# A change to a kernel

A Trainium2 kernel in Tile. Each change is traced through the code before it is run; then its result is given, and at the end why.

## The inputs

From the reference program:

~~~python
D_MODEL = 1024
BATCH = 1
SEQ = 256
DEPTH = 2
EPS = 1e-6
HG_HEADS = 4
HG_HEAD_DIM = 128
HG_DIM = HG_HEADS * HG_HEAD_DIM
GLA_HEADS = 4
GLA_DK = 64
GLA_DV = 128
GLA_KDIM = GLA_HEADS * GLA_DK
GLA_VDIM = GLA_HEADS * GLA_DV
GLA_RANK = 16
GLA_TAU = 16.0
LA_CHUNK = 64
NSA_HEADS = 8
NSA_KV_GROUPS = 2
NSA_REP = NSA_HEADS // NSA_KV_GROUPS
NSA_DH = 64
NSA_DIM = NSA_HEADS * NSA_DH
NSA_KV_DIM = NSA_KV_GROUPS * NSA_DH
CMP_STRIDE = 16
CMP_BLK = 2 * CMP_STRIDE
CMP_HID = 128
SLC_BLK = 64
N_SEL = 16
WIN = 512
Q_BLOCK = 128
ROPE_THETA = 500000.0
ROT_DIM = NSA_DH // 4
N_BRANCH = 3
FF_DIM = ((8 * D_MODEL // 3 + 255) // 256) * 256
IN_SPLITS = (HG_DIM, HG_DIM, HG_DIM, HG_DIM,
             GLA_KDIM, GLA_KDIM, GLA_VDIM, GLA_RANK, GLA_VDIM,
             NSA_DIM, NSA_KV_DIM, NSA_KV_DIM, NSA_KV_DIM, NSA_KV_DIM, NSA_KV_DIM, NSA_KV_DIM,
             3 * NSA_HEADS,
             N_BRANCH * D_MODEL)
IN_COLS = sum(IN_SPLITS)
GRID_W = 64
CTX_LEN = 256
def setup_inputs(seed=0):
    out = dict(first_inputs(seed))
    for name, value in second_inputs(seed + 1).items():
        if name != "x":
            out[name + "_2"] = value
    return out
def setup_inputs(seed=0):
    import zlib
    import numpy as np
    out = dict(_drawn_inputs(seed))
    spreads = {}
    factors = {'hg_lb': 3.184,
     'hg_norm_g': 4.668,
     'gla_norm_g': 4.327,
     'cmp_pos_k': 8.0,
     'ctx_2': 3.136,
     'norm1_g_2': 5.924,
     'norm2_g_2': 4.432,
     'pool_b_2': 7.49,
     'pool_ls_2': 7.775,
     'attn_qg_2': 8.0,
     'attn_kg_2': 8.0,
     'moe_brg_2': 8.0,
     'moe_bre_2': 8.0}
    for name, (base, spread) in spreads.items():
        noise = np.random.default_rng([zlib.crc32(name.encode()), seed]).standard_normal(out[name].shape)
        drawn = base * np.exp(spread * noise) if base else spread * noise
        out[name] = __import__('jax').numpy.asarray(drawn.astype(out[name].dtype))
    for name, factor in factors.items():
        out[name] = (out[name] * factor).astype(out[name].dtype)
    return out
~~~

## The kernel

This version passes the check below. Parts that the changes do not touch are left out, as marked.

~~~python
import numpy as np
import concourse.bass as bass
import concourse.tile as tile
from concourse import mybir
from concourse.masks import make_identity
F32 = mybir.dt.float32
F32R = mybir.dt.float32r
BF = mybir.dt.bfloat16
I32 = mybir.dt.int32
AF = mybir.ActivationFunctionType
ALU = mybir.AluOpType
AX = mybir.AxisListType
PSUM = bass.MemoryType.PSUM
T = 256
D = 1024
KT = 8
FF = 2816
NEG = -float(2.0 ** 100)
EPS = 1e-6
C1 = 0.7978845608028654
def _cols():
    o = {}
    s = 0
    for n, w in (("hq", 512), ("hf", 512), ("hi", 512), ("hog", 512), ("gq", 256), ("gk", 256), ("gv", 512),
                 ("glr", 16), ("gog", 512), ("nq", 512), ("nkc", 128), ("nvc", 128), ("nks", 128), ("nvs", 128),
                 ("nkw", 128), ("nvw", 128), ("ngate", 24), ("mgate", 3072)):
        o[n] = np.arange(s, s + w)
        s += w
    return o
def _order():
    c = _cols()
    cat = np.concatenate
    nq = c["nq"].reshape(2, 4, 64).transpose(1, 0, 2).reshape(-1)
    fm = cat([c["nks"], c["nkw"], c["nkc"], c["nvc"], nq, c["hq"], c["hf"], c["gk"], c["gq"]])
    mg = c["mgate"].reshape(3, 4, 256).transpose(1, 0, 2).reshape(-1)
    ng = c["ngate"].reshape(2, 4, 3).transpose(1, 0, 2).reshape(-1)
    return cat([fm, mg]), cat([c["nvs"], c["nvw"]]), [ng, c["glr"]], [c["hi"], c["hog"], c["gv"], c["gog"]]
def _blocks(w):
    k, m = w.shape[0] // 128, w.shape[1] // 128
    b = w.reshape(k, 128, m, 128).transpose(1, 2, 0, 3).reshape(128, m * k // 16, 2048)
    return b.transpose(1, 0, 2)
def _kt(w):
    k, n = w.shape
    return w.reshape(k // 128, 128, n).transpose(1, 0, 2)
def _vec(v):
    return v.reshape(-1, 128).T
VOFF = {}
def _pack(inp):
# ... lines 49 to 59 left out
    def gu(l):
        w = np.stack([g["w_ffn_gate"][l].reshape(D, 22, 128), g["w_ffn_up"][l].reshape(D, 22, 128)], 2)
        return _blocks(w.reshape(D, 2 * FF))
# ... lines 63 to 66 left out
    def c1(w):
        return w.reshape(16, 128, 128).transpose(1, 0, 2).reshape(128, -1)
# ... lines 69 to 73 left out
    def add(name, a):
        nonlocal off
        VOFF[name] = off
        vs.append(a)
        off += a.shape[1]
# ... lines 79 to 89 left out
    for l in range(2):
# ... lines 91 to 93 left out
        add(f"rb_{l}", np.tile(np.concatenate([g["moe_brg_2"][l], g["moe_bre_2"][l]])[None], (128, 1)))
# ... lines 95 to 98 left out
    for nm in ("q", "k"):
        v = g[f"attn_{nm}g_2"][0]
        add(nm + "g", np.stack([np.tile(v, 2), np.tile(v[perm], 2)], 1))
# ... lines 102 to 119 left out
def _consts():
# ... lines 121 to 128 left out
    R = np.zeros((128, 128), f)
# ... lines 130 to 148 left out
    c["cqk"] = np.stack([np.tile(cm[i * 128:i * 128 + 128], (1, 2)) for i in range(2)], 1).reshape(128, 64)
# ... lines 150 to 166 left out
    R = np.zeros((128, 128), f)
# ... lines 168 to 186 left out
    c["iota"] = np.tile(np.arange(64, dtype=f)[None], (128, 1))
    c["tok"] = p.astype(f)[:, None]
    c["us"] = (p[:, None] < p[None]).astype(f)
    c["pr"] = np.tile(np.concatenate([np.arange(4, 0, -1), np.arange(16, 0, -1)]).astype(f)[None], (128, 1))
    c["e1"] = np.tile(np.arange(16, dtype=f)[None], (128, 1))
# ... lines 192 to 196 left out
    def cat(ks):
        off = {}
        s = 0
        for k in ks:
            off[k] = (s, c[k].shape[1])
            s += c[k].shape[1]
        return np.ascontiguousarray(np.concatenate([c[k] for k in ks], 1).astype(f)), off
# ... lines 204 to 208 left out
class Prog:
    def __init__(self, tc, a, out, ctx, dbg=None):
        self.tc, self.nc, self.a, self.out, self.dbg, self.ctx = tc, tc.nc, a, out, dbg, ctx
        P = lambda name, bufs, **k: ctx.enter_context(tc.tile_pool(name=name, bufs=bufs, **k))
        self.const = P("const", 1)
        self.stg = P("stg", 3)
# ... lines 215 to 224 left out
        self.wx, self.nsp = None, 0
        self.setup()
    def pools(self, ctx):
        return lambda name, bufs, **k: ctx.enter_context(self.tc.tile_pool(name=name, bufs=bufs, **k))
    def pools1(self, ctx):
        P = self.pools(ctx)
# ... lines 231 to 242 left out
        self.zb = self.c1.tile([128, 128], BF, name="zb")
        nc.vector.memset(self.zb, 0.0)
        self.rst = self.c1.tile([128, 512], BF, name="rst")
# ... lines 246 to 248 left out
        for k, (s, w) in a["_off"]["mk"].items():
            t = self.t1()[:, :w]
            nc.gpsimd.dma_start(t, a["mk"][:, s:s + w])
            self.mb[k] = self.c1.tile([128, w], BF, name=k + "b")
            nc.vector.tensor_copy(self.mb[k], t)
        self.lb = self.c1.tile([128, 3, 4], F32, name="lbt")
# ... lines 255 to 259 left out
        self.kcz = self.c1.tile([128, 2, 32], F32, name="kcz")
        nc.gpsimd.memset(self.kcz, 0.0)
        self.vc = self.c1.tile([64, 2, 65], F32, name="vc")
# ... lines 263 to 265 left out
        self.VSW = self.c1.tile([128, 2, 4, 65], F32, name="vsw")
        nc.gpsimd.memset(self.VSW[:, :, :, 64:65], 1.0)
        self.NMr = self.c1.tile([128, 256], F32R, name="nmr")
# ... lines 269 to 271 left out
    def consts(self, k, pool):
        t = pool.tile([128, self.a[k].shape[1]], F32, name="cst_" + k)
        self.nc.gpsimd.dma_start(t, self.a[k])
        return {n: t[:, s:s + w] for n, (s, w) in self.a["_off"][k].items()}
    def t4(self, dt=F32):
        return self.a4.tile([128, 4, 256], dt, tag="a4", name="a4")
    def t2(self, dt=F32):
        return self.a2.tile([128, 2, 256], dt, tag="a2", name="a2")
    def t1(self, dt=F32):
        return self.a1.tile([128, 256], dt, tag="a1", name="a1")
    def mm(self):
        return self.pmm.tile([128, 2, 256], F32, tag="mm", name="mm")
    def mx(self):
        return self.pmx.tile([128, 512], F32, tag="mx", name="mx")
    def small(self, shape, tag, dt=F32, bufs=None):
        return self.sm.tile(shape, dt, tag=tag, name=tag, **({"bufs": bufs} if bufs else {}))
    def dump(self, name, ap):
        if self.dbg is not None and name in self.dbg:
            self.nc.sync.dma_start(self.dbg[name], ap)
    def setup(self):
        nc, a = self.nc, self.a
        vec = self.const.tile([128, a["vec"].shape[1]], F32, name="vec")
        nc.gpsimd.dma_start(vec, a["vec"])
        self.v = lambda name, i, n=1: vec[:, VOFF[name] + i:VOFF[name] + i + n]
        self.idf = self.const.tile([128, 128], F32, name="idf")
        make_identity(nc, self.idf)
        self.idr = self.const.tile([128, 128], F32R, name="idr")
        nc.vector.tensor_copy(self.idr, self.idf)
        self.idb = self.const.tile([128, 128], BF, name="idb")
        nc.vector.tensor_copy(self.idb, self.idf)
        self.one = self.const.tile([128, 8, 2], F32, name="one")
# ... lines 303 to 306 left out
        self.MV = self.const.tile([128, 2, 48, 2], F32, name="MV")
        self.sc = self.const.tile([128, 8, 32], F32, name="sc")
# ... lines 309 to 315 left out
        self.onb = self.const.tile([128, 128], BF, name="onb")
        nc.vector.memset(self.onb, 1.0)
        self.usb = self.const.tile([128, 128], BF, name="usb")
# ... lines 319 to 321 left out
    def load(self, src, n=2048):
        t = self.stg.tile([128, 2048], F32, tag="stg", name="stg")
        if self.gate:
            self.nc.gpsimd.tensor_copy(t[:, :1], self.gate.pop())
        self.nc.sync.dma_start(t[:, :n], src)
        return t
    def load2(self, src):
        t = self.st2.tile([128, 1024], F32, tag="st2", name="st2")
        self.nc.gpsimd.dma_start(t, src)
        return t
    def split(self, t, n=1024):
        nc = self.nc
        self.nsp += 1
        if self.wx and self.nsp % 3 == 0:
            hi, lo = (self.wx.tile([128, 1024], F32R, tag=t, name=t) for t in ("xhi", "xlo"))
        else:
            hi = self.whp.tile([128, 1024], F32R, tag="whi", name="whi")
            lo = self.wlp.tile([128, 1024], F32R, tag="wlo", name="wlo")
        nc.scalar.activation(hi[:, :n], t, AF.Copy)
        nc.vector.tensor_sub(lo[:, :n], t, hi[:, :n])
        return hi, lo
    def stream(self, src):
        st = {"c": None, "h": None}
        def get(i):
            c, h, b = i // 16, i // 8, i % 8
            if st["c"] != c:
                st["c"], st["t"] = c, self.load(src[c])
            if st["h"] != h:
                o = (h % 2) * 1024
                st["h"], st["w"] = h, self.split(st["t"][:, o:o + 1024])
            return tuple(z[:, b * 128:b * 128 + 128] for z in st["w"])
        return get
    def halves(self, src, n):
        if self.early:
            yield from self.early.pop(0)
            return
        t = self.load(src, 2 * n)
        for h in range(2):
            yield self.split(t[:, h * n:h * n + n], n)
    def prod(self, out, get, i0, xs, first=True, last=True):
        nc = self.nc
        n = len(xs)
        for k, (xh, xl) in enumerate(xs):
            hi, lo = get(i0 + k)
            nc.tensor.matmul(out, hi, xh, start=first and k == 0, stop=False)
            nc.tensor.matmul(out, hi, xl, start=False, stop=False)
            nc.tensor.matmul(out, lo, xh, start=False, stop=last and k == n - 1)
    def split_act(self, src, hi, lo, scale=1.0):
        nc = self.nc
        nc.scalar.activation(hi, src, AF.Copy, scale=scale)
        if isinstance(scale, float) and scale == 1.0:
            nc.vector.tensor_sub(lo, src, hi)
        else:
            nc.vector.scalar_tensor_tensor(lo, src, scale, hi, op0=ALU.mult, op1=ALU.subtract)
    def rsqrt(self, v):
        nc = self.nc
# ... lines 378 to 383 left out
        for i in range(3):
            nc.vector.tensor_mul(t, y, y)
            nc.vector.scalar_tensor_tensor(t, t, -0.5, v, op0=ALU.mult, op1=ALU.mult)
            nc.vector.scalar_tensor_tensor(v if i == 2 else y, t, 1.5, y, op0=ALU.add, op1=ALU.mult)
        return v
    def rms(self, x, n=1):
        nc = self.nc
        ps = self.mx()[:, :2 * n].rearrange("p (n i) -> p n i", n=n)
# ... lines 392 to 404 left out
    def spread(self, r):
        pb = self.mx()[:, :256]
        for i in range(2):
            self.nc.tensor.matmul(pb[:, i * 128:i * 128 + 128], r[:, i:i + 1].to_broadcast([128, 128]), self.idf,
                                  start=True, stop=True)
        return pb
    def norm(self, x):
        v = self.small([128, 2], "nv")
        self.nc.vector.tensor_scalar(v, self.rms(x)[:, 0], EPS, None, op0=ALU.add)
        return self.spread(self.rsqrt(v))
    def norm_h(self, x, gname):
        nc = self.nc
        hh = self.hp.tile([128, KT, 256], F32R, tag="hh", name="hh")
        hl = self.hp.tile([128, KT, 256], F32R, tag="hl", name="hl")
# ... lines 419 to 425 left out
        self.r = self.rp.tile([128, 256], F32, tag="rr", name="rr")
        nc.scalar.copy(self.r, self.spread(v[:, 0]))
        return [(hh[:, k], hl[:, k]) for k in range(KT)]
    def bc(self, m, n):
        return m.rearrange("p (o t) -> p o t", o=1).to_broadcast([m.shape[0], n, m.shape[1]])
    def pair(self, get, i, h):
        ps = self.mm()
        for j in range(2):
            self.prod(ps[:, j], get, 8 * i + 8 * j, h)
        self.fill()
        return ps
    def fill(self):
        next(self.todo, None)
    def rows(self, hs, h, W, wide):
        nc = self.nc
        ps = [self.mm().rearrange("p a b -> p (a b)")[:, :W] for i in range(2)]
        for hf, (hi, lo) in enumerate(hs):
# ... lines 443 to 452 left out
    def values(self, l, c, h, half):
        hs = (z for q in range(2) for z in self.halves(self.a["w_tm"][l, 2 * c + q], 1024))
        V = self.a4.tile([128, 2, 512], F32, tag="a4", name="V")
        for i, ps in enumerate(self.rows(hs, h, 512, 2)):
            self.nc.scalar.activation(V[:, i], ps, AF.Copy, scale=self.rt[:, half, i:i + 1])
        return V
    def gates(self, l, c, h):
        nc = self.nc
        hs = (z for q in range(2) for z in self.halves(self.a["w_tm"][l, 2 * c + q], 1024))
        G = self.a4.tile([128, 2, 512], F32, tag="a4", name="G")
        for i, ps in enumerate(self.rows(hs, h, 512, 2)):
            nc.scalar.activation(G[:, i], ps, AF.Tanh, scale=self.rt[:, 1, i:i + 1])
            nc.vector.scalar_tensor_tensor(G[:, i], G[:, i], 1.0, ps, op0=ALU.add, op1=ALU.mult)
        return G
    def mixer(self, l, x):
# ... lines 468 to 470 left out
        qk = self.q8.tile([128, 8, 256], F32, tag="q8", name="qk")
# ... lines 472 to 474 left out
        Q = self.t4()
# ... lines 476 to 482 left out
        XF = self.t4()
        for c in range(2):
            nc.vector.tensor_mul(XF[:, 2 * c:2 * c + 2], self.pair(fm, 12 + 2 * c, h), self.bc(self.r, 2))
        P = self.hgrn(l, Q, XF)
        ps = self.rows(self.halves(a["w_nv"][l], 1024), h, 256, 4)
# ... lines 488 to 490 left out
        hi, lo = self.split(self.load(a["w_sm"][l], KT * 48)[:, :KT * 48], KT * 48)
        ps = self.mm()[:48, 0]
        for k, (xh, xl) in enumerate(h):
# ... lines 494 to 497 left out
        gz = self.q8.tile([64, 256], F32, tag="gz", name="gz")
# ... lines 499 to 501 left out
        V = self.values(l, 0, h, 1)
        G = self.gates(l, 1, h)
# ... lines 504 to 508 left out
        P = self.gla(l, q, k, gz, att[1])
        V = self.values(l, 2, h, 0)
        G = self.gates(l, 3, h)
# ... lines 512 to 516 left out
        def gates(mp):
            for b in range(3):
                t = self.mg.tile([128, 2, 256], F32, tag="mg", name="mg")
                nc.vector.tensor_mul(t, self.pair(fm, 20 + 6 * mp + 2 * b, h), self.bc(self.r, 2))
                nc.scalar.activation(t, t, AF.Tanh, scale=0.5)
                gate[mp, b] = t
        def branch(mp):
# ... lines 524 to 533 left out
            m = self.a4.tile([128, 2, 2, 256], F32R, tag="a4", name="m")
# ... lines 535 to 548 left out
    def level(self, q, k, b, B, nt, scale=1.0):
        nc = self.nc
        H = B // 2
# ... lines 552 to 567 left out
    def cross(self, q, k, b, nt, scale=1.0):
        nc = self.nc
        e = self.t2()
        qe = e.rearrange("p a b -> p (a b)")[:, :nt * 128].rearrange("p (n b) -> p n b", b=128)
        nc.scalar.activation(qe, b[:, :nt, 128:], AF.Exp, scale=scale)
        nc.vector.tensor_mul(qe, qe, q[:, :nt, 128:])
        e = self.t2()
        ke = e.rearrange("p a b -> p (a b)")[:, :nt * 128].rearrange("p (n b) -> p n b", b=128)
        nc.vector.tensor_sub(ke, b[:, :nt, 127:128].to_broadcast([128, nt, 128]), b[:, :nt, :128])
        nc.scalar.activation(ke, ke, AF.Exp, scale=scale)
        nc.vector.tensor_mul(ke, ke, k[:, :nt, :128])
        return qe, ke
    def diag(self, q, k, b, B, nt, tile, scale=1.0):
# ... lines 581 to 583 left out
        X, E = tile(), tile()
# ... lines 585 to 588 left out
        nc.scalar.activation(E, X, AF.Exp, scale=scale)
        nc.scalar.activation(X, X, AF.Exp, scale=-scale)
# ... lines 591 to 593 left out
    def logsig(self, E):
        nc = self.nc
        nc.scalar.activation(E, E, AF.Exp, scale=-1.0)
        nc.scalar.activation(E, E, AF.Ln, bias=1.0)
    def hgrn(self, l, Q, X):
        nc = self.nc
        E = self.t4()
        LF = self.t4()
        K = self.t4()
        nc.scalar.activation(E, X, AF.Abs)
        nc.vector.tensor_scalar(LF, X, 0.0, None, op0=ALU.min)
# ... lines 605 to 623 left out
        P1 = self.mg.tile([128, 4, 128], F32, tag="mg", name="P1")
# ... lines 625 to 644 left out
        ps = self.mx().rearrange("p (h t) -> p h t", h=4)
# ... lines 646 to 649 left out
    def gla(self, l, q, k, gz, nf):
        nc, a = self.nc, self.a
        ps = self.mx().rearrange("p (j t) -> p j t", j=2)
        E = self.t2()
        LF = self.t2()
# ... lines 655 to 668 left out
        P1 = self.mg.tile([128, 4, 128], F32, tag="mg", name="P1")
        PP = P0.rearrange("p (j r) t -> p j r t", r=2)
# ... lines 671 to 684 left out
    def lin_out(self, l, P, V, G, gname):
# ... lines 686 to 712 left out
        for c in range(2):
            pt = self.mx().rearrange("p (h t) -> p h t", h=2)
            y = self.a4.tile([128, 2, 2, 256], F32R, tag="a4", name="y")
# ... lines 716 to 723 left out
    def nsa_keys(self, l, qk):
        nc, a = self.nc, self.a
        cw1 = []
        for i in range(4):
            w = self.a4.tile([128, 1024], F32, tag="a4", name="cw1")
# ... lines 729 to 768 left out
        xg, u = self.t1()[:, :128], self.t1()[:, :128]
# ... lines 770 to 774 left out
        nc.vector.scalar_tensor_tensor(xg, u, 1.0, xg, op0=ALU.add, op1=ALU.mult)
# ... lines 776 to 790 left out
        MX = self.small([128, 2, 8, 3], "mxt")
# ... lines 792 to 819 left out
    def nsa_rows(self, l, att, gz):
# ... lines 821 to 829 left out
        PC = [self.t2(), self.t2()]
# ... lines 831 to 838 left out
        Y = self.t4().rearrange("p a b -> p (a b)").rearrange("p (i g j d) -> p i g j d", i=2, g=2, j=4)
        for j in range(4):
            PT = {}
# ... lines 842 to 875 left out
        for c in range(2):
# ... lines 877 to 881 left out
            y = self.a4.tile([128, 2, 2, 256], F32R, tag="a4", name="y")
            self.split_act(ps, y[:, 0], y[:, 1])
            for k in range(2):
                ys.append((y[:, 0, k], y[:, 1, k]))
        return ys
    def ffn(self, l, x):
# ... lines 888 to 891 left out
        for m in range(22):
            if m % 2 == 0:
                t = self.a4.tile([128, 2, 2, 256], F32R, tag="a4", name="hid")
# ... lines 895 to 901 left out
            self.split_act(s, t[:, 0, m % 2], t[:, 1, m % 2], 0.5)
            hid.append((t[:, 0, m % 2], t[:, 1, m % 2]))
        dn = self.stream(a["w_dn"][l])
        for mp in range(4):
# ... lines 906 to 913 left out
    def pools_a(self, ctx):
        P = self.pools(ctx)
        self.ca = P("ca", 1)
        self.pmx = P("pmx2", 5, space=PSUM)
        self.pad = P("pad2", 3, space=PSUM)
        self.st2 = None
        self.a2 = P("a2b", 12)
        self.mg = P("mgb", 6)
    def pools_m(self, ctx):
        P = self.pools(ctx)
        self.pmm = P("pmm3", 3, space=PSUM)
        self.pmx = P("pmx3", 5, space=PSUM)
        self.wx = P("wx", 2)
        self.b8 = P("b8", 6)
        self.b4 = P("b4", 3)
        self.a2 = P("a2c", 3)
    def pools_b(self, ctx):
        P = self.pools(ctx)
        self.cb = P("cb", 1)
        self.b8 = P("b8b", 9)
        self.b4 = P("b4b", 5)
        self.pmm = P("pmm4", 2, space=PSUM)
        self.pmx = P("pmx4", 2, space=PSUM)
        self.pms = P("pms", 3, space=PSUM)
        self.pmo = P("pmo", 1, space=PSUM)
        self.a2 = P("a2d", 6)
        self.c.update(self.consts("c2", self.cb))
        self.on1 = self.cb.tile([128, 128], F32, name="on1")
        self.nc.vector.memset(self.on1, 1.0)
    def pools_n(self, ctx):
        P = self.pools(ctx)
        self.w2 = P("w2", 7)
        self.cb = P("cn", 1)
        self.b8 = P("b8n", 4)
        self.b4 = P("b4n", 2)
        self.a2 = P("a2n", 3)
        self.pmm = P("pmm5", 2, space=PSUM)
        self.pmx = P("pmx5", 2, space=PSUM)
        self.pmo = P("pmo5", 4, space=PSUM)
        self.on1 = self.cb.tile([128, 128], F32, name="on1")
        self.nc.vector.memset(self.on1, 1.0)
    def adaln(self, l, cs):
        nc, a = self.nc, self.a
        old = None
        for c in list(cs) + [None]:
            ps = self.pad.tile([128, 512], F32, tag="ad", name="ad")
            if c is not None:
                if self.st2 is None:
                    t = self.load(a["w_mod"][l, c])
                    ws = [t[:, :1024], t[:, 1024:]]
                else:
                    ws = [self.load2(a["w_mod"][l, c][:, hf * 1024:hf * 1024 + 1024]) for hf in range(2)]
                for hf in range(2):
                    w = ws[hf].rearrange("p (k n) -> p k n", k=4)
                    for k in range(4):
                        nc.tensor.matmul(ps[32 * k:32 * k + 32, :256], self.sc[:, hf * 4 + k], w[:, k], start=hf == 0,
                                         stop=hf == 1)
            if old is not None:
                o, S = old
# ... lines 973 to 977 left out
            if c is not None:
                S = self.as_.tile([128, 256], F32, tag="as", name="as")
# ... lines 980 to 982 left out
    def mv(self, l, which, seg):
        return self.MV[:, l, which * 8:which * 8 + 8, seg]
    def gain(self, l, gname, which, seg):
        G = self.small([128, 8], "gain")
        self.nc.vector.scalar_tensor_tensor(G, self.mv(l, which, seg), 1.0, self.v(gname, 0, 8), op0=ALU.add,
                                            op1=ALU.mult)
        return G
    def modulate(self, x, l, gname, which, seg, sink):
        nc = self.nc
        G = self.gain(l, gname, which + 1, seg)
        sh = self.mv(l, which, seg)
        r = self.norm(x)
        for kt in range(KT):
            t = self.t1()
            nc.vector.scalar_tensor_tensor(t, x[:, kt], G[:, kt:kt + 1], r, op0=ALU.mult, op1=ALU.mult)
            sink(kt, t, sh[:, kt:kt + 1])
    def ms(self):
        return self.pms.tile([128, 512], F32, tag="ms", name="ms")
    def e8(self, dt=F32):
        return self.b8.tile([128, 8, 256], dt, tag="b8", name="b8")
    def e4(self, shape, dt=F32):
        return self.b4.tile(shape, dt, tag="b4", name="b4")
    def pool(self, x, seg, r, G, src, fin=None):
        nc, a = self.nc, self.a
        A = self.small([128, 2, 8], "pA")
# ... lines 1008 to 1010 left out
        for g in range(4):
# ... lines 1012 to 1015 left out
            pa = self.mg.tile([128, 2, 272], F32, tag="mg", name="pa")
# ... lines 1017 to 1029 left out
            for lev in range(g + 1):
                nx = self.mg.tile([128, 2, 272], F32, tag="mg", name="nx")
# ... lines 1032 to 1052 left out
    def tokens(self, x, l, seg, per, sink):
        nc = self.nc
        G = self.gain(l, f"m2_{l}", 4, seg)
# ... lines 1056 to 1076 left out
        self.R[l, seg] = self.route(l, lg, seg, per)
        yield
    def context(self):
        nc = self.nc
        xc = self.q8.tile([128, KT, 256], F32, tag="q8", name="xc")
# ... lines 1082 to 1085 left out
        def src(g):
            w, iv = (self.t2().rearrange("p a b -> p (a b)") for _ in range(2))
            iv = iv[:, :256]
            nc.gpsimd.dma_start(w, self.a["pw"][g])
            nc.gpsimd.dma_start(iv, self.a["inv"][:, g * 256:g * 256 + 256])
            return w, iv
        yield from self.pool(xc, 1, r, self.gain(0, "m1_0", 1, 1), src)
        nc.gpsimd.dma_start(self.xcd, xc.rearrange("p k t -> p (k t)"))
        def sink(g, ps):
            hi, lo = self.t2(F32R), self.t2(F32R)
            self.split_act(ps, hi, lo)
            for w, z in enumerate((hi, lo)):
                nc.gpsimd.dma_start(self.tokd[w].rearrange("p (i n) -> p i n", i=2)[:, :, g * 256:g * 256 + 256], z)
        yield from self.tokens(xc, 0, 1, 128, sink)
    def latent(self, x):
        nc = self.nc
        w = self.ca.tile([128, 4, 512], F32, name="pw")
        iv = self.ca.tile([128, 4, 256], F32, name="inv")
# ... lines 1104 to 1106 left out
        r, r0, G = self.last_norm(x)
        yield from self.pool(x, 0, r, G, lambda g: (w[:, g], iv[:, g]), (self.v("fin", 0, 8), r0))
        def sink(g, ps):
            s = slice(g * 256, g * 256 + 256)
            self.split_act(ps, self.tok[0][0][:, :, s], self.tok[0][1][:, :, s])
        yield from self.tokens(x, 0, 0, 128, sink)
    def first(self, w, prio, tag):
        nc = self.nc
        n, m = w.shape[1], w.shape[2]
        mx = self.small([128, 2, 1], "f_" + tag + "m")
        oh = self.small([128, 2, 16], "f_" + tag + "o")[:, :, :m]
        m2 = self.small([128, 2, 1], "f_" + tag + "n")
        nc.vector.tensor_reduce(mx, w, axis=AX.X, op=ALU.max)
        nc.vector.tensor_tensor(oh, w, mx.to_broadcast([128, n, m]), op=ALU.is_equal)
        nc.vector.tensor_mul(oh, oh, self.bc(prio, n))
        nc.vector.tensor_reduce(m2, oh, axis=AX.X, op=ALU.max)
        nc.vector.tensor_tensor(oh, oh, m2.to_broadcast([128, n, m]), op=ALU.is_equal)
        return mx, oh
    def route(self, l, ps, seg, per):
        nc = self.nc
        S = self.small
# ... lines 1128 to 1137 left out
        of = S([128, 2, 4], "of")
# ... lines 1139 to 1147 left out
        W = S([128, 2, 2, 1], "W")
# ... lines 1149 to 1181 left out
    def gates_of(self, r):
        nc = self.nc
        g = self.small([128, 2, 16], "gate")
        tmp = self.small([128, 2, 16], "em2")
        nc.vector.tensor_mul(g, r["o"][0], r["W"][:, 0].to_broadcast([128, 2, 16]))
        nc.vector.tensor_mul(tmp, r["o"][1], r["W"][:, 1].to_broadcast([128, 2, 16]))
        nc.vector.tensor_add(g, g, tmp)
        return g
    def every_expert(self, l, tok, R):
        nc, a = self.nc, self.a
        n = len(R)
        hT = []
        for th, tl in tok:
            h = self.e8()
            for i in range(2):
                t = self.whp.tile([128, 1024], F32, tag="whi", name="tf")
                nc.vector.tensor_add(t, th[:, i], tl[:, i])
                for q in range(2):
                    ps = self.mx().rearrange("p (k t) -> p k t", k=4)
                    for k in range(4):
                        s = (4 * q + k) * 128
                        nc.tensor.transpose(ps[:, k], t[:, s:s + 128], self.idf)
                    nc.scalar.copy(h[:, 4 * q:4 * q + 4, i * 128:i * 128 + 128], ps)
            hT.append(h)
        gate = [self.gates_of(r) for r in R]
        Y = [self.e8().rearrange("p a b -> p (a b)").rearrange("p (i n) -> p i n", i=2) for _ in R]
        for y in Y:
            nc.gpsimd.memset(y, 0.0)
        for e in range(16):
            wg = [self.load(a["moe"][l, e, c]).rearrange("p (k n) -> p k n", k=4) for c in range(2)]
            wd = self.load(a["moe"][l, e, 2]).rearrange("p (k n) -> p k n", k=2)
            for t in range(2 * n):
                ts = slice((t % 2) * 128, (t % 2) * 128 + 128)
                ps = self.mm().rearrange("p a b -> p (a b)")
                for k in range(KT):
                    nc.tensor.matmul(ps, hT[t // 2][:, k, ts], wg[k // 4][:, k % 4], start=k == 0, stop=k == KT - 1)
                s = self.t1()
                nc.scalar.activation(s, ps[:, :256], AF.Tanh, scale=0.5)
                nc.vector.scalar_tensor_tensor(s, s, 1.0, ps[:, :256], op0=ALU.add, op1=ALU.mult)
                nc.vector.scalar_tensor_tensor(s, ps[:, 256:], gate[t // 2][:, t % 2, e:e + 1], s, op0=ALU.mult,
                                               op1=ALU.mult)
                pt = self.mx()[:, :256]
                for j in range(2):
                    nc.tensor.transpose(pt[:, j * 128:j * 128 + 128], s[:, j * 128:j * 128 + 128], self.idf)
                h = self.t1()
                nc.scalar.activation(h, pt, AF.Copy, scale=0.5)
                for q in range(2):
                    po = self.mx()
                    qs = slice(q * 512, q * 512 + 512)
                    for k in range(2):
                        nc.tensor.matmul(po, h[:, k * 128:k * 128 + 128], wd[:, k, qs], start=k == 0, stop=k == 1)
                    yv = Y[t // 2][:, t % 2, qs]
                    nc.vector.tensor_add(yv, yv, po)
        return Y
    def count(self, R):
        nc = self.nc
        ci = self.small([128, 1], "ci", I32)
        cn = self.small([128, 1], "cm")
        nc.vector.tensor_max(cn, R[0]["cn"], R[-1]["cn"])
        nc.vector.tensor_copy(ci, cn)
        return nc.values_load(ci[0:1, 0:1], min_val=0, max_val=512, skip_runtime_bounds_check_because="a count of tokens")
    def places(self, r, quad):
        io = self.c["iota"].rearrange("p (a b s) -> p a b s", a=1, b=1).to_broadcast([128, 2, 4, 64])
        d = self.a2.tile([128, 2, 4, 64], F32R, tag="a2", name="Dt")
        pm = r["pm"][:, :, 4 * quad:4 * quad + 4].rearrange("p t (e o) -> p t e o", o=1)
        self.nc.vector.tensor_tensor(d, io, pm.to_broadcast([128, 2, 4, 64]), op=ALU.is_equal)
        return d
    def experts0(self, R):
        nc = self.nc
        for quad in range(4):
            self.quad_all(0, quad, self.tok, [self.places(r, quad) for r in R])
        with self.tc.If(self.count(R) > 64):
            Y = self.every_expert(0, self.tok, R)
            for seg, r in enumerate(R):
                nc.gpsimd.memset(r["W"][:, 0], 1.0)
                nc.gpsimd.memset(r["W"][:, 1], 0.0)
                for i in range(2):
                    r0 = 2048 + (2 * seg + i) * 128
                    nc.sync.dma_start(self.eb[r0:r0 + 128, :], Y[seg][:, i])
                    tmp = self.small([128, 1], "tk")
                    nc.vector.tensor_scalar(tmp, self.c["tok"], float(r0), None, op0=ALU.add)
                    nc.vector.tensor_copy(r["si"][:, 0, i], tmp)
    def combine0(self, r, seg, x):
        nc = self.nc
        rows = []
        for i in range(2):
            g = self.b8.tile([128, 2, 1024], F32, tag="b8", name="rows")
            for k in range(2):
                nc.gpsimd.indirect_dma_start(out=g[:, k], out_offset=None, in_=self.eb[:, :],
                                             in_offset=bass.IndirectOffsetOnAxis(ap=r["si"][:, k, i, 0:1], axis=0))
            w = self.t1().rearrange("p (k t) -> p k t", k=2)
            for k in range(2):
                nc.vector.tensor_scalar(w[:, k], self.idf, r["W"][:, k, i], None, op0=ALU.mult)
            rows.append((g, w))
        if seg:
            self.gate = [g[:, 1, :1]] * 3
        for kp in range(4):
            ps = self.mx().rearrange("p (j t) -> p j t", j=2)
            for j in range(2):
                s = (2 * kp + j) * 128
                for i, (g, w) in enumerate(rows):
                    for k in range(2):
                        nc.tensor.matmul(ps[:, j, i * 128:i * 128 + 128], g[:, k, s:s + 128], w[:, k], start=k == 0,
# ... lines 1285 to 1289 left out
    def combine(self, l, r, i):
        nc = self.nc
        z = []
        for k in range(2):
            g = self.e4([128, 1024])
            nc.gpsimd.indirect_dma_start(out=g, out_offset=None, in_=self.eb[l][:, :],
                                         in_offset=bass.IndirectOffsetOnAxis(ap=r["si"][:, k, i, 0:1], axis=0))
            z.append(g)
        nc.vector.tensor_scalar(z[0], z[0], r["W"][:, 0, i], None, op0=ALU.mult)
        nc.vector.scalar_tensor_tensor(z[0], z[1], r["W"][:, 1, i], z[0], op0=ALU.mult, op1=ALU.add)
        return z[0]
    def quad_all(self, l, quad, tok, Dt):
        nc, a = self.nc, self.a
        X = [[self.b8.tile([128, 4, 4, 2, 64], F32R, tag="b8", name="xg") for w in range(2)] for hf in range(2)]
        for k in range(KT):
            for seg in range(2):
                ps = self.mm()
                for w in range(2):
                    for t in range(2):
                        nc.tensor.matmul(ps[:, w], tok[seg][w][:, t, k * 128:k * 128 + 128],
                                         Dt[seg][:, t].rearrange("p e s -> p (e s)"), start=t == 0, stop=t == 1)
                v = ps.rearrange("p w (e s) -> p w e s", e=4)
                nc.scalar.copy(X[k // 4][0][:, k % 4, :, seg], v[:, 0])
                nc.vector.tensor_copy(X[k // 4][1][:, k % 4, :, seg], v[:, 1])
        for el in range(4):
            e = 4 * quad + el
            ps = self.mm().rearrange("p a b -> p (a b)")
            for c in range(2):
                for hf, (hi, lo) in enumerate(self.halves(a["moe"][l, e, c], 1024)):
                    for kk in range(2):
                        k = c * 4 + hf * 2 + kk
                        xh, xl = (X[c][w][:, hf * 2 + kk, el].rearrange("p g s -> p (g s)") for w in range(2))
                        s = slice(kk * 512, kk * 512 + 512)
                        nc.tensor.matmul(ps, xh, hi[:, s], start=k == 0, stop=False)
                        nc.tensor.matmul(ps, xh, lo[:, s], start=False, stop=False)
                        nc.tensor.matmul(ps, xl, hi[:, s], start=False, stop=k == KT - 1)
            s = self.t1()
            nc.scalar.activation(s, ps[:, :256], AF.Tanh, scale=0.5)
            nc.vector.scalar_tensor_tensor(s, s, 1.0, ps[:, :256], op0=ALU.add, op1=ALU.mult)
            nc.vector.tensor_mul(s, ps[:, 256:], s)
            pt = self.mx()[:, :256]
            for j in range(2):
                nc.tensor.transpose(pt[:, j * 128:j * 128 + 128], s[:, j * 128:j * 128 + 128], self.idf)
            hh, hl = self.t1(F32R), self.t1(F32R)
            self.split_act(pt, hh, hl, 0.5)
            po = [self.mx() for q in range(2)]
            for k, (hi, lo) in enumerate(self.halves(a["moe"][l, e, 2], 1024)):
                ks = slice(k * 128, k * 128 + 128)
                for q in range(2):
                    qs = slice(q * 512, q * 512 + 512)
                    nc.tensor.matmul(po[q], hh[:, ks], hi[:, qs], start=k == 0, stop=False)
                    nc.tensor.matmul(po[q], hh[:, ks], lo[:, qs], start=False, stop=False)
                    nc.tensor.matmul(po[q], hl[:, ks], hi[:, qs], start=False, stop=k == 1)
            eo = self.e4([128, 1024])
            for q in range(2):
                nc.scalar.copy(eo[:, q * 512:q * 512 + 512], po[q])
            nc.gpsimd.dma_start(self.eb[e * 128:e * 128 + 128, :], eo)
    def quad_few(self, l, quad, tok, D, gate, g2r, y):
        nc, a = self.nc, self.a
        X = self.b8.tile([128, 8, 4, 64], F32, tag="b8", name="xg")
        for kp in range(4):
            ps = self.mm()
            for j in range(2):
                k = 2 * kp + j
                for i, (w, t) in enumerate(((0, 0), (0, 1), (1, 0), (1, 1))):
                    nc.tensor.matmul(ps[:, j], tok[w][:, t, k * 128:k * 128 + 128], D[:, t].rearrange("p e s -> p (e s)"),
                                     start=i == 0, stop=i == 3)
            nc.scalar.copy(X[:, 2 * kp:2 * kp + 2].rearrange("p k e s -> p k (e s)"), ps)
        for pr in range(2):
            e0 = 4 * quad + 2 * pr
# ... lines 1360 to 1366 left out
            ct = self.t1(F32R)
            nc.scalar.copy(ct, pt[:, :256])
            gc = self.small([128, 1], "tk")
            for i in range(2):
# ... lines 1371 to 1397 left out
            for q in range(2):
                eo = self.b4.tile([128, 512], F32, tag="eo", name="eo")
                eh, el = (self.b4.tile([128, 512], F32R, tag=t, name=t) for t in ("eh", "el"))
# ... lines 1401 to 1406 left out
    def chunk(self, src):
        n = self.nchunk = (getattr(self, "nchunk", -1) + 1) % 14
        if n >= 10:
            t = [p.tile([128, 1024], F32, tag=g, name="wq") for p, g in ((self.whp, "whi"), (self.wlp, "wlo"))]
# ... lines 1411 to 1415 left out
        else:
            t = self.w2.tile([128, 2048], F32, tag="w2", name="w2")
            self.nc.sync.dma_start(t, src)
        return [t[:, :1024], t[:, 1024:]]
    def attn(self, x, xc):
        nc, a = self.nc, self.a
        hs = []
        for seg, xx in enumerate((x, xc)):
            th, tl = self.e8(F32R), self.e8(F32R)
            def sink(kt, t, sh, th=th, tl=tl):
                nc.scalar.activation(th[:, kt], t, AF.Identity, bias=sh)
                nc.vector.scalar_tensor_tensor(tl[:, kt], t, sh, th[:, kt], op0=ALU.add, op1=ALU.subtract)
# ... lines 1428 to 1436 left out
        KA = self.b8.tile([128, 2, 2, 512], F32R, tag="b8", name="KA")
        KB = self.b8.tile([128, 2, 2, 512], F32R, tag="b8", name="KB")
# ... lines 1439 to 1444 left out
        def project(c):
            ps = self.pair(qkw, 2 * c + 2, hs[0])
            sq, q = self.t2(), self.t2()
            nc.scalar.activation(sq, ps, AF.Square)
            nc.scalar.copy(q, ps)
            return sq, q
        q0 = project(0)
        kk = self.e8()[:, :4].rearrange("p a b -> p (a b)").rearrange("p (m s t) -> p m s t", m=2, s=2)
# ... lines 1453 to 1464 left out
        KL = self.b4.tile([128, 2, 512], F32R, tag="b4", name="KL")
# ... lines 1466 to 1485 left out
        V = self.b4.tile([128, 4, 256], F32, tag="b4", name="va")
        wv = list(self.halves(a["wv"], 1024))
        for seg in range(2):
# ... lines 1489 to 1491 left out
        QQ = [self.b8.tile([128, 2, 2, 2, 256], F32R, tag="b8", name="QQ") for _ in range(2)]
# ... lines 1493 to 1497 left out
        def queries(c, sq, q):
            QA, QB = QQ[c % 2][:, 0], QQ[c % 2][:, 1]
# ... lines 1500 to 1519 left out
            MX = self.small([128, 2, 2, 2], "amx")
# ... lines 1521 to 1538 left out
        def heads(c):
            QA, QB = QQ[c % 2][:, 0], QQ[c % 2][:, 1]
            po = self.ms().rearrange("p (m t) -> p m t", m=2)
            su = self.pmo.tile([128, 256], F32, tag="su", name="su")
            for m in range(2):
                PT = [self.e4([128, 4, 256]) for g in range(2)]
# ... lines 1545 to 1569 left out
            O = self.e4([128, 2, 256])
# ... lines 1571 to 1586 left out
    def wide(self, out, r):
        for g in range(2):
            self.nc.tensor.matmul(out[64 * g:64 * g + 64], r[:, g:g + 1].to_broadcast([128, 64]), self.idf, start=True,
                                  stop=True)
    def headrms(self, ps, n):
        v = self.small([128, 16], "hv")[:, :n]
        self.nc.vector.tensor_scalar(v, ps.rearrange("p a b c -> p (a b c)"), EPS, None, op0=ALU.add)
        return self.rsqrt(v)
    def block2(self, x):
        from contextlib import ExitStack
        with ExitStack() as ctx:
            self.c2 = self.pools(ctx)("c2", 1)
            self.xc = self.c2.tile([128, KT, 256], F32, name="xc")
# ... lines 1600 to 1607 left out
    def layer0(self, x, xc, tp):
        from contextlib import ExitStack
        nc = self.nc
        self.tok = [[tp.tile([128, 2, 1024], F32R, name=f"tok{s}{w}") for w in range(2)] for s in range(2)]
        with ExitStack() as ca:
            self.pools_a(ca)
            nc.gpsimd.dma_start(xc.rearrange("p k t -> p (k t)"), self.xcd)
            for w in range(2):
                nc.gpsimd.dma_start(self.tok[1][w].rearrange("p i n -> p (i n)"), self.tokd[w])
            for _ in self.latent(x):
                self.fill()
            for _ in self.todo:
                pass
        with ExitStack() as cm:
            self.pools_m(cm)
            R = [self.R[0, 0], self.R[0, 1]]
            self.experts0(R)
            for seg, xx in enumerate((x, xc)):
                self.combine0(R[seg], seg, xx)
        self.wx = None
    def layer1(self, x):
        nc = self.nc
        g2r = self.cb.tile([128, 1024], F32, name="g2r")
        for q in range(2):
            ps = self.mm().rearrange("p a b -> p (a b)")
            for k in range(4):
                t = self.t1()[:, :128]
                nc.vector.tensor_scalar(t, self.idf, self.mv(1, 5, 0)[:, q * 4 + k:q * 4 + k + 1], None, op0=ALU.mult)
                nc.tensor.matmul(ps[:, k * 128:k * 128 + 128], self.on1, t, start=True, stop=True)
            nc.scalar.copy(g2r[:, q * 512:q * 512 + 512], ps)
        tok = [self.e8(F32R).rearrange("p a b -> p (a b)").rearrange("p (i n) -> p i n", i=2) for w in range(2)]
        def sink(g, ps):
            s = slice(g * 256, g * 256 + 256)
            self.split_act(ps, tok[0][:, :, s], tok[1][:, :, s])
        for _ in self.tokens(x, 1, 0, 64, sink):
            pass
        r = self.R[1, 0]
        gate = self.gates_of(r)
        def residual(ps, i, q, stop):
            for k in range(4):
                nc.tensor.matmul(ps[:, k * 128:k * 128 + 128], x[:, q * 4 + k, i * 128:i * 128 + 128], self.idf,
                                 start=k == 0, stop=stop and k == 3)
        y = [[self.pmo.tile([128, 512], F32, tag="y", name="y") for q in range(2)] for i in range(2)]
        for i in range(2):
            for q in range(2):
                residual(y[i][q], i, q, False)
        for quad in range(4):
            self.quad_few(1, quad, tok, self.places(r, quad), gate, g2r, y)
        o = [self.whp.tile([128, 1024], F32, tag="whi", name="o") for i in range(2)]
        for i in range(2):
            for q in range(2):
                (nc.scalar.copy if q else nc.vector.tensor_copy)(o[i][:, q * 512:q * 512 + 512], y[i][q])
        with self.tc.If(self.count([r]) > 64):
            Y, = self.every_expert(1, [tok], [r])
            for i in range(2):
                nc.vector.tensor_mul(Y[:, i], Y[:, i], g2r)
                for q in range(2):
# ... lines 1665 to 1668 left out
        for i in range(2):
            nc.sync.dma_start(self.out[i * 128:i * 128 + 128, :], o[i])
    def rows_behind(self):
        nc = self.nc
        z = self.t4().rearrange("p a b -> p (a b)")
        nc.gpsimd.memset(z, 0.0)
        self.eb = self.dr.tile([2560, 1024], F32, name="eb")
        for t in range(4):
            nc.gpsimd.dma_start(self.eb[2048 + t * 128:2176 + t * 128, :], z)
    def run(self):
        from contextlib import ExitStack
        nc = self.nc
        self.R = {}
        self.xcd = self.dr.tile([128, 2048], F32, name="xcd")
        self.tokd = [self.dr.tile([128, 2048], F32R, name=f"tokd{w}") for w in range(2)]
        x = self.xp.tile([128, KT, 256], F32, tag="x", name="x")
        with ExitStack() as c1:
            self.pools1(c1)
            nc.sync.dma_start(x, self.a["xT"].rearrange("p (k t) -> p k t", k=KT))
            for l, todo in enumerate((self.adaln(0, range(24)), self.adaln(1, range(12)))):
                self.todo = todo
                self.mixer(l, x)
# ... lines 1691 to 1702 left out
    def last_norm(self, x):
# ... lines 1704 to 1710 left out
        G = self.gain(0, "m1_0", 1, 0)
        nc.vector.tensor_mul(G, G, fin)
        r = self.spread(v[:, 1])
        r0 = self.t1()
        nc.scalar.copy(r0, self.spread(v[:, 0]))
        return r, r0, G
_OUT = (1, 256, 1024)
def kernel(**inputs):
# ... lines 1719 to 1726 left out
    a = {k: nc.dram_tensor(f"in_{k}", v.shape, mybir.dt.from_np(v.dtype), kind="ExternalInput").ap()
         for k, v in arrays.items()}
    a["_off"] = off
    out = nc.dram_tensor("out_0", (T, D), F32, kind="ExternalOutput").ap()
# ... lines 1731 to 1736 left out
~~~

## The check

Each version is built for the chip and then run in the instruction-level simulator with its race detector on. The run must end, and the outputs must be finite and agree with the reference within bounds. A version can fail by a data race, a semaphore race, a deadlock, NaN or inf, wrong values, a read of memory that it has not written, or a refusal by the build. The simulator fills memory that was never written with NaN and refuses most reads of bytes that still belong to an earlier tile. Tile gives a tile its slot at its first write; tiles of one tag take their slots in the order in which the code first writes them, while other ready work may be reordered; a deadlock over slots is found when the kernel is built.

## Change 1, to the kernel above

~~~diff
--- before.py
+++ after.py
@@ -338,7 +338,7 @@
             hi = self.whp.tile([128, 1024], F32R, tag="whi", name="whi")
             lo = self.wlp.tile([128, 1024], F32R, tag="wlo", name="wlo")
         nc.scalar.activation(hi[:, :n], t, AF.Copy)
-        nc.vector.tensor_sub(lo[:, :n], t, hi[:, :n])
+        (nc.gpsimd if self.wx and self.nsp % 6 == 0 else nc.vector).tensor_sub(lo[:, :n], t, hi[:, :n])
         return hi, lo
     def stream(self, src):
         st = {"c": None, "h": None}
@@ -924,7 +924,7 @@
         self.pmm = P("pmm3", 3, space=PSUM)
         self.pmx = P("pmx3", 5, space=PSUM)
         self.wx = P("wx", 2)
-        self.b8 = P("b8", 6)
+        self.b8 = P("b8", 3)
         self.b4 = P("b4", 3)
         self.a2 = P("a2c", 3)
     def pools_b(self, ctx):
@@ -1190,9 +1190,9 @@
     def every_expert(self, l, tok, R):
         nc, a = self.nc, self.a
         n = len(R)
-        hT = []
-        for th, tl in tok:
-            h = self.e8()
+        hT = self.b8.tile([128, n, KT, 256], F32, tag="b8", name="hT")
+        for seg, (th, tl) in enumerate(tok):
+            h = hT[:, seg]
             for i in range(2):
                 t = self.whp.tile([128, 1024], F32, tag="whi", name="tf")
                 nc.vector.tensor_add(t, th[:, i], tl[:, i])
@@ -1202,11 +1202,9 @@
                         s = (4 * q + k) * 128
                         nc.tensor.transpose(ps[:, k], t[:, s:s + 128], self.idf)
                     nc.scalar.copy(h[:, 4 * q:4 * q + 4, i * 128:i * 128 + 128], ps)
-            hT.append(h)
         gate = [self.gates_of(r) for r in R]
-        Y = [self.e8().rearrange("p a b -> p (a b)").rearrange("p (i n) -> p i n", i=2) for _ in R]
-        for y in Y:
-            nc.gpsimd.memset(y, 0.0)
+        Y = self.b8.tile([128, n, 2, 1024], F32, tag="b8", name="Y")
+        nc.gpsimd.memset(Y, 0.0)
         for e in range(16):
             wg = [self.load(a["moe"][l, e, c]).rearrange("p (k n) -> p k n", k=4) for c in range(2)]
             wd = self.load(a["moe"][l, e, 2]).rearrange("p (k n) -> p k n", k=2)
@@ -1214,7 +1212,7 @@
                 ts = slice((t % 2) * 128, (t % 2) * 128 + 128)
                 ps = self.mm().rearrange("p a b -> p (a b)")
                 for k in range(KT):
-                    nc.tensor.matmul(ps, hT[t // 2][:, k, ts], wg[k // 4][:, k % 4], start=k == 0, stop=k == KT - 1)
+                    nc.tensor.matmul(ps, hT[:, t // 2, k, ts], wg[k // 4][:, k % 4], start=k == 0, stop=k == KT - 1)
                 s = self.t1()
                 nc.scalar.activation(s, ps[:, :256], AF.Tanh, scale=0.5)
                 nc.vector.scalar_tensor_tensor(s, s, 1.0, ps[:, :256], op0=ALU.add, op1=ALU.mult)
@@ -1230,7 +1228,7 @@
                     qs = slice(q * 512, q * 512 + 512)
                     for k in range(2):
                         nc.tensor.matmul(po, h[:, k * 128:k * 128 + 128], wd[:, k, qs], start=k == 0, stop=k == 1)
-                    yv = Y[t // 2][:, t % 2, qs]
+                    yv = Y[:, t // 2, t % 2, qs]
                     nc.vector.tensor_add(yv, yv, po)
         return Y
     def count(self, R):
@@ -1257,7 +1255,7 @@
                 nc.gpsimd.memset(r["W"][:, 1], 0.0)
                 for i in range(2):
                     r0 = 2048 + (2 * seg + i) * 128
-                    nc.sync.dma_start(self.eb[r0:r0 + 128, :], Y[seg][:, i])
+                    nc.sync.dma_start(self.eb[r0:r0 + 128, :], Y[:, seg, i])
                     tmp = self.small([128, 1], "tk")
                     nc.vector.tensor_scalar(tmp, self.c["tok"], float(r0), None, op0=ALU.add)
                     nc.vector.tensor_copy(r["si"][:, 0, i], tmp)
@@ -1265,7 +1263,9 @@
         nc = self.nc
         rows = []
         for i in range(2):
-            g = self.b8.tile([128, 2, 1024], F32, tag="b8", name="rows")
+            if i == 0:
+                G = self.b8.tile([128, 2, 2, 1024], F32, tag="b8", name="rows")
+            g = G[:, i]
             for k in range(2):
                 nc.gpsimd.indirect_dma_start(out=g[:, k], out_offset=None, in_=self.eb[:, :],
                                              in_offset=bass.IndirectOffsetOnAxis(ap=r["si"][:, k, i, 0:1], axis=0))
@@ -1300,7 +1300,7 @@
         return z[0]
     def quad_all(self, l, quad, tok, Dt):
         nc, a = self.nc, self.a
-        X = [[self.b8.tile([128, 4, 4, 2, 64], F32R, tag="b8", name="xg") for w in range(2)] for hf in range(2)]
+        X = [self.b8.tile([128, 4, 4, 2, 2, 64], F32R, tag="b8", name="xg") for hf in range(2)]
         for k in range(KT):
             for seg in range(2):
                 ps = self.mm()
@@ -1308,9 +1308,8 @@
                     for t in range(2):
                         nc.tensor.matmul(ps[:, w], tok[seg][w][:, t, k * 128:k * 128 + 128],
                                          Dt[seg][:, t].rearrange("p e s -> p (e s)"), start=t == 0, stop=t == 1)
-                v = ps.rearrange("p w (e s) -> p w e s", e=4)
-                nc.scalar.copy(X[k // 4][0][:, k % 4, :, seg], v[:, 0])
-                nc.vector.tensor_copy(X[k // 4][1][:, k % 4, :, seg], v[:, 1])
+                (nc.vector.tensor_copy if k % 2 else nc.scalar.copy)(
+                    X[k // 4][:, k % 4, :, :, seg].rearrange("p e w s -> p w e s"), ps.rearrange("p w (e s) -> p w e s", e=4))
         for el in range(4):
             e = 4 * quad + el
             ps = self.mm().rearrange("p a b -> p (a b)")
@@ -1318,7 +1317,7 @@
                 for hf, (hi, lo) in enumerate(self.halves(a["moe"][l, e, c], 1024)):
                     for kk in range(2):
                         k = c * 4 + hf * 2 + kk
-                        xh, xl = (X[c][w][:, hf * 2 + kk, el].rearrange("p g s -> p (g s)") for w in range(2))
+                        xh, xl = (X[c][:, hf * 2 + kk, el, w].rearrange("p g s -> p (g s)") for w in range(2))
                         s = slice(kk * 512, kk * 512 + 512)
                         nc.tensor.matmul(ps, xh, hi[:, s], start=k == 0, stop=False)
                         nc.tensor.matmul(ps, xh, lo[:, s], start=False, stop=False)
@@ -1658,7 +1657,7 @@
             for q in range(2):
                 (nc.scalar.copy if q else nc.vector.tensor_copy)(o[i][:, q * 512:q * 512 + 512], y[i][q])
         with self.tc.If(self.count([r]) > 64):
-            Y, = self.every_expert(1, [tok], [r])
+            Y = self.every_expert(1, [tok], [r])[:, 0]
             for i in range(2):
                 nc.vector.tensor_mul(Y[:, i], Y[:, i], g2r)
                 for q in range(2):
~~~

### Trace

1. The hunks in order.
   - `split`: every sixth split while `self.wx` is set sends its subtraction to GpSimd (tags stg, xhi, xlo).
   - `pools_m`: pool b8 goes from 6 buffers to 3.
   - `every_expert`: one `hT` tile `[128, n, 8, 256]` and one `Y` tile `[128, n, 2, 1024]` replace n tiles each. The matmul, add and DMA indices follow.
   - `experts0`: `Y[:, seg, i]`.
   - `combine0`: one tile `G` `[128, 2, 2, 1024]` per segment, with `g = G[:, i]`.
   - `quad_all`: two X tiles `[128, 4, 4, 2, 2, 64]` replace four, with one copy per PSUM tile on alternating engines.
   - `layer1`: takes `[:, 0]` of the result.

2. Space. The old X tile holds 4·4·2·64 = 2048 fp32, or 8192 bytes. Six of them take 49152 bytes. The new X tile holds 4096 fp32, or 16384 bytes. With n = 2, `hT` is 2·8·256 = 4096 elements, `Y` is 2·2·1024 = 4096, and `G` is 4096. Three slots of 16384 bytes are again 49152. In `layer1` n = 1, so `hT` and `Y` are 8192 bytes each, equal to the `e8()` tiles they replace in b8n. The budget does not move.

3. Can GpSimd take the subtraction? The Trainium skill says that GpSimd cannot touch PSUM, so the operands matter. In the printed callers `t` is a slice of a `load` tile from `self.stg`, which is SBUF. `hi` and `lo` come from `self.wx`, also SBUF. The condition `self.nsp % 6 == 0` implies `self.nsp % 3 == 0`, so this is always an xhi/xlo pair. All operands begin at partition 0 with equal shapes `[128, n]`. The output tile stays F32R, the dtype that the later matmul reads, and a floating-point subtraction has the same meaning on both engines.

4. Is the new producer ordered? `hi` is written on ScalarE and read on GpSimd, and `lo` goes on to TensorE. These are ordinary tile accesses in a tile context, so semaphores are generated from the access history. Among GpSimd's neighbours here are the `eo` DMA starts, and later the indirect gathers. The skill's warning that the Q7 cores are not ordered among themselves applies to a Pool instruction reading partitions that another core wrote in the preceding one. The subtraction reads `t`, loaded by a sync DMA, and `hi`, written by ScalarE, so it has no such input. Sharing the port with VectorE costs time only.

5. The X copy. For k = 0, seg = 0 the destination `X[0][:, 0, :, :, 0]` has shape `[128, 4, 2, 64]`, permuted to `[128, 2, 4, 64]` with strides w 128, e 256, s 1. The source `ps` `[128, 2, 256]` becomes `[128, 2, 4, 64]`. The shapes agree, and there are three free dimensions beside the partition, within a 4-D pattern. For k = 5, seg = 1 it is X[1], row 1, offset 64 inside each 128, on VectorE. For k = 7 it is X[1], row 3. Each (k, seg) writes its own 512 elements, and the 16 copies fill both tiles: 2·4096 = 8·2·512.

6. The read side. `X[c][:, hf * 2 + kk, el, w]` is `[128, 2, 64]` with strides 64 and 1, merged to 128 contiguous elements. For c = 1, hf = 1, kk = 1, k = 7 it reads row 3, which k = 7 wrote at the same w. Thus `xh` is still the high part of both segments and `xl` the low part.

7. PSUM of that copy. One 2 KiB bank holds both w halves. Each group of two matmuls (t = 0, 1) ends before the other starts, so the second `start` clears bits only of a finished group. The single copy reads both halves after all four matmuls. One engine now evacuates the bank where two did before, so no pair of readers meets in it.

8. Do three slots deadlock across quads? Quad 0 takes slots 0 and 1. Quad 1's X0 takes slot 2, first written at k = 0. Its X1, at k = 4, needs slot 0, released after quad 0's last c = 0 matmul at el = 3. That matmul's `ps` is first written before quad 1's gather tiles, because tag mm keeps code order. The three mm slots can fill with waiting gather tiles only after el = 3 has its own. el = 3 needs stg, the weight-split slots, a1, pmx and b4, none of which a quad 1 gather holds. The wait therefore points only backwards. Quads 2 and 3 repeat the pattern, eight X tiles in all.

9. After the quads, inside the If, `hT` and `Y` need two of three slots, with X finished. `Y` is fully zeroed by `nc.gpsimd.memset(Y, 0.0)` before any `tensor_add(yv, yv, po)`. `hT` is covered for every seg, i and q: two segments, two column halves, four k each. In the matmuls t = 0..3 maps to `hT[:, t // 2, k, ts]`, so t = 3 reads segment 1, columns 128 to 255. `Y[:, 1, 1, qs]` is its output, and `Y[:, seg, i]` of shape `[128, 1024]` is stored. `layer1` gets `[128, 2, 1024]`, the old shape; four lines of its use are left out.

10. `combine0`. `G` is made at i = 0 and reused at i = 1, two tiles in all for three slots. Is every row gathered before it is read? i = 0, 1 and k = 0, 1 write the four `[128, 1024]` rows through `out=g[:, k]`, and `g[:, k, s:s + 128]` reads them. Lines 1285 to 1289 are left out.

11. The gate outlives the pool. `self.gate = [g[:, 1, :1]] * 3` now points into segment 1's `G`, so its release covers 16 KiB instead of 8 KiB until `load` pops the third entry. Could a later pool's tile wait for it while the pops wait for that tile? Each pop is `nc.gpsimd.tensor_copy(t[:, :1], self.gate.pop())`, needing just a stg slot and the gathered bytes. There are three pops and three stg slots, which depend on earlier weight users, so no pop needs an attention buffer first. The order in `block2` is left out, but these printed lines give no cycle.

12. Weighing up. Space, shapes, coverage and slot order all hold. The riskiest new access is the permuted one-shot X copy, closed by `X[c][:, hf * 2 + kk, el, w]` reading exactly the layout written. Next is the lengthened hold on `G`, closed by the stg-only need of the gate copy. The forecast is that the version passes.

Verdict before the run: it passes the check (chance of passing: 86 in 100).

### Result

The version passed the check.

## Why change 1 passed

A near version deadlocked:

~~~text
DeadlockException: Deadlock detected!
Tile b8_14869 (needed by I-14871, InstMemset from kernel.py::1209) is waiting for a slot of tag 'b8' (without tag= or offset=, a tile's tag is its name) of pool 'b8' (bufs=3); all of that tag's slots are held by b8_14800, b8_14829, b8_14868.
Tile mx_15062 (needed by I-15063, InstMatmult from kernel.py::1232) is waiting for a slot of tag 'mx' (without tag= or offset=, a tile's tag is its name) of pool 'pmx3' (bufs=5); all of that tag's slots are held by mx_14948, mx_14952, mx_14974, mx_14978, mx_15058.
[cut]
~~~

From that version to this one (the hunks that bear on the fault; 2 others are left out):

~~~diff
--- before.py
+++ after.py
@@ -1191,7 +1191,7 @@
         nc, a = self.nc, self.a
         n = len(R)
-        hT = []
-        for th, tl in tok:
-            h = self.e8()
+        hT = self.b8.tile([128, n, KT, 256], F32, tag="b8", name="hT")
+        for seg, (th, tl) in enumerate(tok):
+            h = hT[:, seg]
             for i in range(2):
                 t = self.whp.tile([128, 1024], F32, tag="whi", name="tf")
@@ -1203,9 +1203,7 @@
                         nc.tensor.transpose(ps[:, k], t[:, s:s + 128], self.idf)
                     nc.scalar.copy(h[:, 4 * q:4 * q + 4, i * 128:i * 128 + 128], ps)
-            hT.append(h)
         gate = [self.gates_of(r) for r in R]
-        Y = [self.e8().rearrange("p a b -> p (a b)").rearrange("p (i n) -> p i n", i=2) for _ in R]
-        for y in Y:
-            nc.gpsimd.memset(y, 0.0)
+        Y = self.b8.tile([128, n, 2, 1024], F32, tag="b8", name="Y")
+        nc.gpsimd.memset(Y, 0.0)
         for e in range(16):
             wg = [self.load(a["moe"][l, e, c]).rearrange("p (k n) -> p k n", k=4) for c in range(2)]
@@ -1215,5 +1213,5 @@
                 ps = self.mm().rearrange("p a b -> p (a b)")
                 for k in range(KT):
-                    nc.tensor.matmul(ps, hT[t // 2][:, k, ts], wg[k // 4][:, k % 4], start=k == 0, stop=k == KT - 1)
+                    nc.tensor.matmul(ps, hT[:, t // 2, k, ts], wg[k // 4][:, k % 4], start=k == 0, stop=k == KT - 1)
                 s = self.t1()
                 nc.scalar.activation(s, ps[:, :256], AF.Tanh, scale=0.5)
@@ -1231,5 +1229,5 @@
                     for k in range(2):
                         nc.tensor.matmul(po, h[:, k * 128:k * 128 + 128], wd[:, k, qs], start=k == 0, stop=k == 1)
-                    yv = Y[t // 2][:, t % 2, qs]
+                    yv = Y[:, t // 2, t % 2, qs]
                     nc.vector.tensor_add(yv, yv, po)
         return Y
~~~

The change cuts pool `b8` from `self.b8 = P("b8", 6)` to 3 slots, and `every_expert` is where that could most easily break. For n = 2 it must hold the transposed tokens for both segments through the loop of 16 experts, together with the sums for both segments.

The near version still called `self.e8()` twice for `hT` and twice for `Y`: four live tiles. Its message fits. The tile waiting is `b8_14869`, needed by I-14871, an InstMemset at line 1209, which in that version is `nc.gpsimd.memset(y, 0.0)`, with 3 slots held by `b8_14800`, `b8_14829` and `b8_14868`. Those are the two `hT` tiles and the first `Y`: counting tiles and instructions in the printed order, each `hT` with its transposes takes 29 numbers and the two `gates_of` calls take 10. None can be released, since later matmuls and `tensor_add(yv, yv, po)` still use them. The full `mx` tag is likely a consequence: `po` tiles wait for additions into the `Y` never zeroed.

This version allocates `hT = self.b8.tile([128, n, KT, 256], ...)` and `Y = self.b8.tile([128, n, 2, 1024], ...)`: two tiles of 16384 bytes in three slots. The deciding rule, from the message, is that a tile waits while all slots of its tag are held. The kernel before the change had six slots for the four tiles.

The trace in hindsight. The forecast was right. Step 9 decided it: "`hT` and `Y` need two of three slots, with X finished", the very count that the near version exceeds with four. Recounted: step 2's 6·8192 = 3·16384 = 49152, step 5's 16·512 = 8192 elements and step 8's eight X tiles all hold. Steps 9, 10 and 11 rested partly on left-out lines (the rest of `layer1` and `combine0`, and `block2`). The pass settles, for the build and simulator, the slot order of steps 8 and 11, the permuted copy and the GpSimd subtraction of steps 3 to 6; on a chip these are not run.

To carry over. When a change cuts a pool's `bufs` and merges tiles to make up for it, count for every user of that tag the tiles alive at once, including those in an `If` branch, against the new number of slots.
